# A change to a kernel

A Trainium2 kernel in raw Bass. Each change is traced through the code before it is run; then its result is given, and at the end why.

## The inputs

From the reference program:

~~~python
D_MODEL = 1024
BATCH = 1
SEQ = 256
DEPTH = 1
HEAD_DIM = 64
MIX_WIDTH = D_MODEL
A_HEADS = (MIX_WIDTH // 2) // HEAD_DIM
A_KV_HEADS = 2
B_HEADS = (MIX_WIDTH - A_HEADS * HEAD_DIM) // HEAD_DIM
B_KV_HEADS = 2
A_W = A_HEADS * HEAD_DIM
A_KV_W = A_KV_HEADS * HEAD_DIM
B_W = B_HEADS * HEAD_DIM
B_KV_W = B_KV_HEADS * HEAD_DIM
IN_WIDTH = A_W + 2 * A_KV_W + B_W + 2 * B_KV_W
Q_BLOCK = 128
WINDOW = 128
GRID_W = 64
ROPE_THETA = 10000.0
REL_BUCKETS = 32
REL_MAX_DIST = 128
N_GROUPS = 4
EXPERTS_PER_GROUP = 8
TOP_K = 2
D_EXPERT = D_MODEL // 2
EPS = 1e-6
NEG_INF = -1e30
kernel_name = "hymba_axial_window_hmoe_encoder"
_drawn_inputs = setup_inputs
def setup_inputs(seed: int = 0) -> dict:
    key = jax.random.key(seed)
    ks = jax.random.split(key, 20)
    L, D, F = DEPTH, D_MODEL, D_EXPERT
    G, E = N_GROUPS, EXPERTS_PER_GROUP
    nrm = lambda k, shape, scale: jax.random.normal(k, shape, jnp.float32) * scale
    return {
        "x": nrm(ks[0], (BATCH, SEQ, D), 1.0),
        "norm1_g": 1.0 + nrm(ks[1], (L, D), 0.02),
        "w_in": nrm(ks[2], (L, D, IN_WIDTH), D ** -0.5),
        "qn_g": 1.0 + nrm(ks[3], (L, HEAD_DIM), 0.02),
        "kn_g": 1.0 + nrm(ks[4], (L, HEAD_DIM), 0.02),
        "sink": nrm(ks[5], (L, B_HEADS), 0.5),
        "rel_bias": nrm(ks[6], (REL_BUCKETS, B_HEADS), 0.5),
        "gnorm_a": 1.0 + nrm(ks[7], (L, A_W), 0.02),
        "gnorm_b": 1.0 + nrm(ks[8], (L, B_W), 0.02),
        "w_o": nrm(ks[9], (L, MIX_WIDTH, D), MIX_WIDTH ** -0.5),
        "norm2_g": 1.0 + nrm(ks[10], (L, D), 0.02),
        "w_group": nrm(ks[11], (L, D, G), D ** -0.5),
        "b_group": nrm(ks[12], (L, G), 0.01),
        "w_expert": nrm(ks[13], (L, D, G * E), D ** -0.5),
        "b_expert": nrm(ks[14], (L, G * E), 0.01),
        "w_gate": nrm(ks[15], (L, G, E, D, F), D ** -0.5),
        "w_up": nrm(ks[16], (L, G, E, D, F), D ** -0.5),
        "w_down": nrm(ks[17], (L, G, E, F, D), F ** -0.5),
        "final_g": 1.0 + nrm(ks[18], (D,), 0.02),
    }
def setup_inputs(seed=0):
    import zlib
    import numpy as np
    out = dict(_drawn_inputs(seed))
    spreads = {}
    factors = {'kn_g': 4.1,
     'sink': 8.0,
     'gnorm_a': 9.588,
     'gnorm_b': 10.763,
     'b_group': 26.473,
     'b_expert': 34.55,
     'final_g': 8.332,
     'norm2_g': 4.556}
    for name, (base, spread) in spreads.items():
        noise = np.random.default_rng([zlib.crc32(name.encode()), seed]).standard_normal(out[name].shape)
        drawn = base * np.exp(spread * noise) if base else spread * noise
        out[name] = __import__('jax').numpy.asarray(drawn.astype(out[name].dtype))
    for name, factor in factors.items():
        out[name] = (out[name] * factor).astype(out[name].dtype)
    return out
~~~

## The kernel

This version passes the check below. Parts that the changes do not touch are left out, as marked.

~~~python
from contextlib import ExitStack
import numpy as np
import concourse.bass as bass
from concourse import mybir
F32 = mybir.dt.float32
I32 = mybir.dt.int32
BF16 = mybir.dt.bfloat16
ALU = mybir.AluOpType
ACT = mybir.ActivationFunctionType
AX_X = mybir.AxisListType.X
P = 128
D = 1024
S = 256
TT = S // P
HD = 64
KC = D // P
IN_W = 1536
WINDOW = 128
BUCKETS = 32
GRID_W = 64
GROUPS, PER_GROUP = 4, 8
EXPERTS = GROUPS * PER_GROUP
F = D // 2
FC = F // P
EPS = 1e-6
NEG = -1e30
CAP = 64
PAIRS = EXPERTS // 2
SLOT = 4096
RING = 9
FIRST_FILL = 5
BODY = 3
TRIPS = (PAIRS - 1) // BODY
LAST_DOWN = FIRST_FILL + 6 * (PAIRS - 1) + 4
C_ID, C_UP, C_ONE, C_IOTA = 0, 128, 256, 384
C_COS = C_IOTA + CAP
C_SIN = C_COS + TT * HD
C_ORD = C_SIN + TT * HD
C_ALL = C_ORD + 8
def shape_constants():
    c = np.zeros((P, C_ALL), np.float32)
    c[:, C_ID:C_ID + P] = np.eye(P)
    c[:, C_UP:C_UP + P] = np.triu(np.ones((P, P)), 1)
    c[:, C_ONE:C_ONE + P] = 1.0
    c[:, C_IOTA:C_IOTA + CAP] = np.arange(1, CAP + 1)
    half = HD // 2
    inv = np.float32(10000.0) ** (-np.arange(0, half, 2, dtype=np.float32) / np.float32(half))
    row = np.repeat(np.arange(S // GRID_W), GRID_W).astype(np.float32)[:, None] * inv
    col = np.tile(np.arange(GRID_W), S // GRID_W).astype(np.float32)[:, None] * inv
    ang = np.concatenate([row, row, col, col], -1).reshape(TT, P, HD).transpose(1, 0, 2)
    sign = np.tile(np.repeat(np.array([-1.0, 1.0], np.float32), half // 2), 2)
    c[:, C_COS:C_COS + TT * HD] = np.cos(ang).reshape(P, -1)
    c[:, C_SIN:C_SIN + TT * HD] = (np.sin(ang) * sign).reshape(P, -1)
    c[:, C_ORD:C_ORD + 8] = np.arange(8, 0, -1)
    rel = 2 * P - 1 - np.arange(4 * P)
    n = np.abs(rel)
    nb = BUCKETS // 2
    far = nb // 2 + (np.log(np.maximum(n, 1).astype(np.float32) / np.float32(nb // 2))
                     / np.float32(np.log(WINDOW / (nb // 2))) * np.float32(nb - nb // 2)).astype(np.int32)
    bucket = np.where(rel > 0, nb, 0) + np.where(n < nb // 2, n, np.minimum(far, nb - 1))
    onehot = (np.arange(BUCKETS)[:, None] == bucket[None, :]).astype(np.float32)
    return c, onehot
def bcast(ap, axis, n):
    v = ap.unsqueeze(axis)
    shape = list(v.shape)
    shape[axis] = n
    return v.broadcast_to(shape)
def fill_slot(f):
    return f % RING
def fill_count(f):
    return f // RING + (0 if f % RING < 3 else 1)
def build_encoder(nc, x, norm1_g, w_in, qn_g, kn_g, sink, rel_bias, gnorm_a, gnorm_b, w_o, norm2_g,
                  w_group, b_group, w_expert, b_expert, w_gate, w_up, w_down, final_g, consts, onehot, out):
    bias_line = nc.dram_tensor("bias_line", [8, 4 * P], F32, kind="Internal").ap()
# ... lines 75 to 78 left out
    gate_e = w_gate[0].rearrange("g e (p c) f -> (g e) p (c f)", p=P)
    up_e = w_up[0].rearrange("g e (p c) f -> (g e) p (c f)", p=P)
    down_e = w_down[0].rearrange("g e (c p) d -> (g e) p c d", p=P)
    with ExitStack() as ctx:
        def sb(name, cols, dt=F32, parts=P):
            return ctx.enter_context(nc.sbuf_tensor(name, [parts, cols], dt))
        def sem(name):
            return ctx.enter_context(nc.semaphore(name))
        ring = sb("ring", RING * SLOT)
        h = sb("h", TT * D)[:].rearrange("p (t d) -> p t d", t=TT)
        region_x = sb("region_x", 2048)
# ... lines 90 to 103 left out
        order8 = cst[:, C_ORD:C_ORD + 8]
        slots = [ring[:, s * SLOT:(s + 1) * SLOT] for s in range(RING)]
        w_in_sb = ring[:, 0:KC * IN_W].rearrange("p (c n) -> p c n", c=KC)
        w_o_sb = ring[:, 3 * SLOT:5 * SLOT].rearrange("p (c n) -> p c n", c=KC)
        early = slots[3]
        bias_sb = early[:, 0:3072].rearrange("p (h j) -> p h j", h=8)
        rope_c = early[:, 3072:3328].rearrange("p (a t d) -> p a t d", a=2, t=TT)
# ... lines 111 to 117 left out
        o_junk = g2b[:, 768:1024].bitcast(BF16)
        xT = region_x[:].rearrange("p (c t) -> p c t", c=KC)
        o_sb = region_x[:].rearrange("p (t d) -> p t d", t=TT)
        hTr = region_x[:].rearrange("p (c t) -> p c t", c=KC)
        xgT = region_x[:, 0:1024].rearrange("p (c s) -> p c s", c=KC)
        y_slots = region_x[:, 1024:2048]
        qk = region_q[:].rearrange("p (t b d) -> p t b d", t=TT, b=20)
# ... lines 125 to 131 left out
        qkT = region_t[:].rearrange("p (b t) -> p b t", b=10)
        hn = region_t[:, 0:2048].rearrange("p (t c k) -> p t c k", t=TT, c=KC)
        v_sb = region_v[:].rearrange("p (t h d) -> p t h d", t=TT, h=4)
        probs = region_p[:].rearrange("p (b l k) -> p b l k", b=2, l=4)
# ... lines 136 to 142 left out
        gT = sb("gT", 24)
        router_w = region_t[:, 2048:2048 + KC * 36].rearrange("p (c n) -> p c n", c=KC)
        router_b = sb("router_b", 36)
        sink_b = sb("sink_b", 8)
# ... lines 147 to 161 left out
        sso = stat[:, 192:196].rearrange("p (g t) -> p g t", g=2)
        ro = stat[:, 196:200].rearrange("p (g t) -> p g t", g=2)
        ss2, rstd2 = stat[:, 200:202], stat[:, 202:204]
        ssf, rstdf = stat[:, 204:206], stat[:, 206:208]
        at = [0]
        def scratch(n):
            at[0] += n
            return region_p[:, at[0] - n:at[0]]
        logits = scratch(TT * 36).rearrange("p (t n) -> p t n", t=TT)
        gmax, gsum, gw, top = scratch(TT), scratch(TT), scratch(TT), scratch(TT)
        m1, m2, e2, w1, w2 = (scratch(TT) for _ in range(5))
        g_off = scratch(TT * 4).rearrange("p (t n) -> p t n", t=TT)
        g_exp = scratch(TT * 4).rearrange("p (t n) -> p t n", t=TT)
        g_hot = scratch(TT * 4).rearrange("p (t n) -> p t n", t=TT)
        el_masked = scratch(TT * 32)
        el, first_e, hot1, hot2, w8, eq8 = (scratch(TT * 8).rearrange("p (t n) -> p t n", t=TT) for _ in range(6))
        chosen = scratch(TT * 32).rearrange("p (t e) -> p t e", t=TT)
        over_max = scratch(1)
        ps = [ctx.enter_context(nc.psum_tensor(f"bank{b}", [P, 512], F32)) for b in range(8)]
        GATE, UP, GD0, GD1, TR, PW, SC0, SC1 = range(8)
        consts_in, x_in, small_in, line_stored, bias_in, gain_in = map(sem, ("consts_in", "x_in", "small_in", "line_stored", "bias_in", "gain_in"))
        x1_in, onehot_in, g2_in, final_g_in, router_in, router_w_in = map(sem, ("x1_in", "onehot_in", "g2_in", "final_g_in", "router_in", "router_w_in"))
        w_in_in = [sem(f"w_in_in{c}") for c in range(KC)]
        last_down_in = [sem(f"last_down_in{c}") for c in range(FC)]
        slot_in = [sem(f"slot_in{s}") for s in range(RING)]
        gains_turned, line_ready, line_cut, line_masked = map(sem, ("gains_turned", "line_ready", "line_cut", "line_masked"))
        x_turned, xT_ready, ssx_ready, rstd1_ready = map(sem, ("x_turned", "xT_ready", "ssx_ready", "rstd1_ready"))
        qkv_done, qkv_cut, rope_tables, squared, ssq_ready, rq_ready, roped, k_roped = map(sem, ("qkv_done", "qkv_cut", "rope_tables", "squared", "ssq_ready", "rq_ready", "roped", "k_roped"))
        qk_turned, qkT_ready, scored, max_ready, sink_ready, probs_ready, sink_done = map(sem, ("qk_turned", "qkT_ready", "scored", "max_ready", "sink_ready", "probs_ready", "sink_done"))
        probs_turned, probsT_dve, probsT_act, weighted_v, o_ready = map(sem, ("probs_turned", "probsT_dve", "probsT_act", "weighted_v", "o_ready"))
        sso_ready, ro_ready, mix_turned, mixT_ready, projected, h_added = map(sem, ("sso_ready", "ro_ready", "mix_turned", "mixT_ready", "projected", "h_added"))
        ss2_ready, rstd2_ready, hn_ready, h_turned, hTr_act, hTr_dve, routed, gexp_ready, e2_ready, router_ready = map(
            sem, ("ss2_ready", "rstd2_ready", "hn_ready", "h_turned", "hTr_act", "hTr_dve", "routed", "gexp_ready", "e2_ready", "router_ready"))
        gexp_asked, e2_asked, chosen_ready, ranked, flag_ready = map(sem, ("gexp_asked", "e2_asked", "chosen_ready", "ranked", "flag_ready"))
        k_squared, ssk_ready, hg_ready = map(sem, ("k_squared", "ssk_ready", "hg_ready"))
        dve_chain, pool_chain = sem("dve_chain"), sem("pool_chain")
        pick_ready, gathered, picks_turned, xg_act, xg_dve = map(sem, ("pick_ready", "gathered", "picks_turned", "xg_act", "xg_dve"))
        gate_done, up_done, silu_done, act_done, act_turned, hT_ready = map(sem, ("gate_done", "up_done", "silu_done", "act_done", "act_turned", "hT_ready"))
        down_done, y_ready, place_ready, scattered, sc_free = map(sem, ("down_done", "y_ready", "place_ready", "scattered", "sc_free"))
        ov_turned, ov_nT, ov_free, ov_in, ov_gu, ov_silu, ov_act, ov_act_turned, ov_hT, ov_y, ov_added = map(
            sem, ("ov_turned", "ov_nT", "ov_free", "ov_in", "ov_gu", "ov_silu", "ov_act", "ov_act_turned", "ov_hT", "ov_y", "ov_added"))
        ssf_ready, rstdf_ready, out_ready, stored = map(sem, ("ssf_ready", "rstdf_ready", "out_ready", "stored"))
        KV, QB, QA = range(3)
        STEPS = [(g, jg, qt) for g in (1, 0) for qt in range(TT) for jg in range(2)]
        def landed(eng, f_base, f_const):
            eng.wait_ge(slot_in[fill_slot(f_const)], 16 * fill_count(f_const) + 32 * f_base)
        block = ctx.enter_context(nc.Block())
        @block.sync
        def _(sp):
            sp.dma_start(cst[:], consts).then_inc(consts_in, 16)
            for t, arrived in enumerate((x_in, x1_in)):
                sp.dma_start(h[:, t, :], x_t[t]).then_inc(arrived, 16)
            sp.dma_start(gain_rows[0:8, :], norm1_g.rearrange("l (c p) -> (l c) p", p=P)).then_inc(gain_in, 16)
            sp.dma_start(gain_rows[8:12, :], gnorm_a.rearrange("l (c p) -> (l c) p", p=P)).then_inc(gain_in, 16)
            sp.dma_start(gain_rows[12:16, :], gnorm_b.rearrange("l (c p) -> (l c) p", p=P)).then_inc(gain_in, 16)
            sp.dma_start(gain_rows[16:24, :], norm2_g.rearrange("l (c p) -> (l c) p", p=P)).then_inc(gain_in, 16)
            for c in range(KC):
                if c == 3:
                    sp.wait_ge(line_stored, 16)
# ... lines 221 to 224 left out
            def load(pair, m, fill):
                s = fill_slot(fill)
                src = (gate_e, up_e, down_e)[m // 2]
                e = 2 * pair + m % 2
                if m // 2 == 2:
                    dst = slots[s].rearrange("p (c d) -> p c d", c=FC)
                    one = src[bass.ds(e, 1)].rearrange("a p c d -> (a p) c d")
                else:
                    dst = slots[s]
                    one = src[bass.ds(e, 1)].rearrange("a p n -> (a p) n")
                sp.dma_start(dst, one).then_inc(slot_in[s], 16)
            def wait_used(pair, m):
                back = 6 * pair + m - RING
                prev, what = (pair - 2, m - 3 + 6) if m < 3 else (pair - 1, m - 3)
                done = (gate_done, up_done, down_done)[what // 2]
                sp.wait_ge(done, (prev + 1) * (2 if what // 2 == 2 else 1))
            for pair in range(1 + BODY):
                for m in range(6):
                    fill = FIRST_FILL + 6 * pair + m
                    back = fill - RING
                    if pair == 1 and m == 1:
# ... lines 246 to 254 left out
                    load(pair, m, fill)
                if pair == 1:
                    break
            for pair in range(1, 1 + BODY):
                for m in range(6):
                    fill = FIRST_FILL + 6 * pair + m
                    back = fill - RING
                    if pair == 1 and m == 0:
                        continue
                    if back < FIRST_FILL:
                        sp.wait_ge(projected, 8)
                    else:
                        wait_used(pair, m)
                    load(pair, m, fill)
            def refill(trip, j, matrices):
                for m in matrices:
                    pair = trip * BODY + (1 + j)
                    wait_used(pair, m)
                    load(pair, m, FIRST_FILL + 6 * (1 + j) + m)
            with sp.Fori(1, TRIPS - 1) as trip:
                for j in range(BODY):
                    refill(trip, j, range(6))
            for j in range(BODY - 1):
                refill(TRIPS - 1, j, range(6))
            refill(TRIPS - 1, BODY - 1, range(4))
            wait_used(PAIRS - 1, 4)
            wait_used(PAIRS - 1, 5)
            for c in range(FC):
                for a in range(2):
                    sp.dma_start(slots[fill_slot(LAST_DOWN + a)][:, c * D:(c + 1) * D], down_e[2 * (PAIRS - 1) + a][:, c]).then_inc(last_down_in[c], 16)
            sp.wait_ge(flag_ready, 1)
            over = sp.value_load(over_flag[0:1, 0:1], min_val=0, max_val=1)
            with sp.If(over > 0):
                sp.wait_ge(down_done, 2 * PAIRS)
                with sp.Fori(0, EXPERTS) as e:
                    sp.wait_ge(ov_free, e + 1)
                    sp.dma_start(slots[0], gate_e[bass.ds(e, 1)].rearrange("a p n -> (a p) n")).then_inc(ov_in, 16)
                    sp.dma_start(slots[1], up_e[bass.ds(e, 1)].rearrange("a p n -> (a p) n")).then_inc(ov_in, 16)
                    sp.dma_start(slots[2].rearrange("p (c d) -> p c d", c=FC),
                                 down_e[bass.ds(e, 1)].rearrange("a p c d -> (a p) c d")).then_inc(ov_in, 16)
                sp.wait_ge(ov_in, 48 * EXPERTS)
            for t in range(TT):
                sp.wait_ge(out_ready, t + 1)
                sp.dma_start(out_t[t], final_out[:, t, :]).then_inc(stored, 16)
            sp.wait_ge(stored, 16 * TT)
        @block.gpsimd
        def _(pool):
            n = [0]
            def link(ins):
                n[0] += 1
                ins.then_inc(pool_chain, 1)
                pool.wait_ge(pool_chain, n[0])
            def rstd(dst, src, width, cols, ready):
                link(pool.tensor_scalar(dst, src, 1.0 / width, EPS, ALU.mult, ALU.add))
                pool.tensor_tensor(dst, dst, neg_half[:, 0:cols], ALU.pow).then_inc(ready, 1)
            pool.memset(neg_half, -0.5)
            pool.memset(v_sb[:, :, :, 64], 1.0)
# ... lines 312 to 349 left out
            for t in range(TT):
# ... lines 351 to 355 left out
                rstd(rq[t], ssq[t], HD, 8, rq_ready)
            for k, (g, t) in enumerate(((1, 0), (1, 1), (0, 0), (0, 1))):
                pool.wait_ge(sso_ready, k + 1)
                rstd(ro[:, g, t:t + 1], sso[:, g, t:t + 1], D // 2, 1, ro_ready)
            pool.wait_ge(g2_in, 16)
            pool.wait_ge(scored, 8)
            for t in range(TT):
                pool.wait_ge(ss2_ready, t + 1)
                rstd(rstd2[:, t:t + 1], ss2[:, t:t + 1], D, 1, rstd2_ready)
                pool.tensor_tensor(hn[:, t].rearrange("p c k -> p k c"), h[:, t, :].rearrange("p (k c) -> p k c", c=KC),
                                   g2b[:].rearrange("p (k c) -> p k c", c=KC), ALU.mult).then_inc(hg_ready, 1)
            for t in range(TT):
                pool.wait_ge(ssf_ready, t + 1)
                rstd(rstdf[:, t:t + 1], ssf[:, t:t + 1], D, 1, rstdf_ready)
        @block.scalar
        def _(act):
# ... lines 372 to 390 left out
            act.wait_ge(rstd1_ready, 1)
            def cut(t, n, bank):
                r1, r8 = rstd1[:, t:t + 1], rstd1_8[:, t:t + 1]
                if n == KV:
                    both = ps[bank][:].rearrange("p (g w h d) -> p w g h d", g=2, w=2, h=2)
                    keys = qk[:, t].rearrange("p (g b) d -> p g b d", g=2)[:, :, 8:10, :]
                    vals = v_sb[:, t].rearrange("p (g h) d -> p g h d", g=2)[:, :, :, 0:64]
                    act.activation(keys, both[:, 0], ACT.Copy, scale=r1)
                    last = act.activation(vals, both[:, 1], ACT.Copy, scale=r1)
                else:
                    b0, scale = (10, r8) if n == QB else (0, r1)
                    dst = qk[:, t, b0:b0 + 8, :].rearrange("p (j g) d -> p g j d", g=2)
                    last = act.activation(dst, ps[bank][:].rearrange("p (g j d) -> p g j d", g=2, j=4), ACT.Copy, scale=scale)
                last.then_inc(qkv_cut, 1)
            act.wait_ge(qkv_done, 1)
# ... lines 406 to 427 left out
            def cut_probs(s):
                act.wait_ge(probs_turned, 2 * s + 2)
                if s >= 2:
                    act.wait_ge(weighted_v, s - 1)
                act.activation(probsT[:, s % 2, 1], ps[5][:].rearrange("p (l q) -> p l q", l=4), ACT.Copy).then_inc(probsT_act, 1)
            def square_o(g, t, k):
                act.wait_ge(o_ready, k)
                w = o_sb[:, t, 512 * g:512 * g + 512]
                if (g, t) != (1, 0):
                    act.wait_ge(sso_ready, 2 * (1 - g) + t)
                act.activation(o_junk, w, ACT.Square, accum_out=sso[:, g, t:t + 1]).then_inc(sso_ready, 1)
# ... lines 439 to 462 left out
            act.activation(h_junk, h[:, 0, :], ACT.Square, accum_out=ss2[:, 0:1]).then_inc(ss2_ready, 1)
            for k, (t, b) in enumerate(((0, 0), (0, 1), (1, 0))):
                act.wait_ge(h_turned, k + 1)
                act.activation(hTr[:, 4 * b:4 * b + 4, t * P:(t + 1) * P], ps[4 + 2 * t + b][:].rearrange("p (c t) -> p c t", c=4),
# ... lines 467 to 479 left out
            act.dma_start(final_gb, final_g.partition_broadcast(P)).then_inc(final_g_in, 16)
            def gathered_out(i):
                act.wait_ge(gathered, 2 * i + 1)
                act.activation(xgT[:, 0:4, :], ps[GD0][:].rearrange("p (c s) -> p c s", c=4), ACT.Copy).then_inc(xg_act, 1)
            def silu(i):
                act.wait_ge(gate_done, i + 1)
                if not isinstance(i, int) or i > 0:
                    act.wait_ge(act_done, i)
                act.activation(silu_sb, ps[GATE][:], ACT.Silu).then_inc(silu_done, 1)
            def down_out(i):
                act.wait_ge(scattered, 4 * i + 4)
                for half in range(2):
                    act.wait_ge(down_done, 2 * i + 1 + half)
                    act.activation(y_slots[:, 512 * half:512 * half + 512], ps[GD0 + half][:], ACT.Copy).then_inc(y_ready, 1)
# ... lines 494 to 510 left out
            for t in range(TT):
                act.wait_ge(sc_free, 4 * (PAIRS - 1) + 2 * t + 4)
                act.activation(final_out[:, t, :], h[:, t, :], ACT.Square, accum_out=ssf[:, t:t + 1]).then_inc(ssf_ready, 1)
        @block.vector
        def _(dve):
            n = [0]
            def link(ins):
                n[0] += 1
                ins.then_inc(dve_chain, 1)
                dve.wait_ge(dve_chain, n[0])
# ... lines 521 to 557 left out
            def cut_probs(s):
                dve.wait_ge(probs_turned, 2 * s + 1)
                if s >= 2:
                    dve.wait_ge(weighted_v, s - 1)
                dve.tensor_copy(probsT[:, s % 2, 0], ps[4][:].rearrange("p (l q) -> p l q", l=4)).then_inc(probsT_dve, 1)
            def outputs(s):
# ... lines 564 to 576 left out
                last.then_inc(o_ready, 1)
            def mix_out(g, t, k, bank=7):
                dve.wait_ge(mix_turned, k)
                dve.tensor_tensor(mixT[:, 1 - g, t], ps[bank][:].rearrange("p (c t) -> p c t", c=4),
                                  bcast(gT[:, 8 + 4 * g:12 + 4 * g], 2, P), ALU.mult).then_inc(mixT_ready, 1)
            def add_projection(g, t, half, k, bank):
                dve.wait_ge(projected, k)
                if g == 0:
                    dve.wait_ge(h_added, 4)
                part = h[:, t, 512 * half:512 * half + 512]
                dve.scalar_tensor_tensor(part, ps[bank][:], ro[:, g, t:t + 1], part, ALU.mult, ALU.add).then_inc(h_added, 1)
            def turn_out(k, t):
                dve.wait_ge(qk_turned, k)
                dve.tensor_copy(qkT[:, 0:4, t * P:(t + 1) * P], ps[7][:].rearrange("p (b t) -> p b t", b=4)).then_inc(qkT_ready, 1)
# ... lines 591 to 673 left out
            def first_of(hot, source, value):
                if value is None:
                    link(dve.tensor_scalar(eq8, source, 0.0, None, ALU.is_equal))
                else:
                    link(dve.tensor_tensor(eq8, source, bcast(value, 2, 8), ALU.is_equal))
                link(dve.tensor_tensor(eq8, eq8, bcast(order8, 1, TT), ALU.mult))
                link(dve.tensor_reduce(top, eq8, AX_X, ALU.max))
                link(dve.tensor_tensor(hot, eq8, bcast(top, 2, 8), ALU.is_equal))
# ... lines 682 to 709 left out
            def picks(i):
                r1 = rank1[:, :, bass.ds(2 * i, 2)]
                wt = weight[:, :, bass.ds(2 * i, 2)]
                to = pick.rearrange("p t (a s) -> p t a s", a=2)
                to_w = pick_w.rearrange("p t (a s) -> p t a s", a=2)
                return r1, wt, to, to_w
            def make_picks(i, chain_at):
                r1, wt, to, to_w = picks(i)
                dve.tensor_tensor(to, bcast(bcast(iota1, 1, 2), 1, TT), bcast(r1, 3, CAP), ALU.is_equal).then_inc(dve_chain, 1)
                dve.wait_ge(dve_chain, chain_at)
                dve.tensor_tensor(to_w, to, bcast(wt, 3, CAP), ALU.mult).then_inc(pick_ready, 1)
            def gathered_out(i):
                dve.wait_ge(gathered, 2 * i + 2)
                dve.tensor_copy(xgT[:, 4:8, :], ps[GD1][:].rearrange("p (c s) -> p c s", c=4)).then_inc(xg_dve, 1)
            def hT_out(i):
                dve.wait_ge(act_turned, i + 1)
                dve.tensor_copy(hT, ps[TR][:].rearrange("p (c s) -> p c s", c=FC)).then_inc(hT_ready, 1)
            def product(i):
                dve.wait_ge(silu_done, i + 1)
                dve.wait_ge(up_done, i + 1)
                dve.tensor_tensor(act_sb, silu_sb, ps[UP][:], ALU.mult).then_inc(act_done, 1)
            def add_outputs(i):
                for k in range(4):
                    dve.wait_ge(scattered, 4 * i + k + 5)
                    part = h[:, k // 2, 512 * (k % 2):512 * (k % 2) + 512]
                    dve.tensor_tensor(part, part, ps[SC0 + k % 2][:], ALU.add).then_inc(sc_free, 1)
            def places_out(i):
                dve.wait_ge(picks_turned, i + 1)
                dve.wait_ge(scattered, 4 * i + 4)
                dve.tensor_copy(place_w, ps[PW][:, 0:256]).then_inc(place_ready, 1)
            make_picks(0, n[0] + 1)
            n[0] += 1
            dve.engine_nop().then_inc(sc_free, 2)
            dve.tensor_scalar(weight_over, rank1[:, :, 0:32], float(CAP), None, ALU.is_gt)
            link(dve.tensor_reduce(over_max, ps[1][0:P, 64:96], AX_X, ALU.max))
            dve.tensor_tensor(weight_over, weight_over, weight[:, :, 0:32], ALU.mult)
            dve.tensor_scalar(over_flag[0:1, 0:1], over_max[0:1, :], float(CAP), None, ALU.is_gt).then_inc(flag_ready, 1)
            gathered_out(0)
            dve.wait_ge(picks_turned, 1)
            make_picks(1, n[0] + 1)
            n[0] += 1
            product(0)
            places_out(0)
            base = n[0]
            with dve.Fori(0, TRIPS) as trip:
                for j in range(BODY):
                    i = trip * BODY + (1 + j)
                    gathered_out(i)
                    hT_out(trip * BODY + j)
                    dve.wait_ge(picks_turned, i + 1)
                    make_picks(trip * BODY + (2 + j), trip * BODY + (base + j + 1))
                    product(i)
                    add_outputs(trip * BODY + j)
                    places_out(i)
            n[0] = base + BODY * TRIPS
            hT_out(PAIRS - 1)
            add_outputs(PAIRS - 1)
            over = dve.value_load(over_flag[0:1, 0:1], min_val=0, max_val=1)
            with dve.If(over > 0):
                ov_nT_sb = slots[3].rearrange("p (c t) -> p c t", c=16)
                for t in range(TT):
                    dve.wait_ge(ov_turned, t + 1)
                    for b in range(2):
                        last = dve.tensor_copy(ov_nT_sb[:, 4 * b:4 * b + 4, t * P:(t + 1) * P],
                                               ps[5 + b][:].rearrange("p (c t) -> p c t", c=4))
                    last.then_inc(ov_nT, 1)
                dve.engine_nop().then_inc(ov_free, 1)
                with dve.Fori(0, EXPERTS) as e:
                    for t in range(TT):
                        dve.wait_ge(ov_silu, e * TT + (t + 1))
                        dve.scalar_tensor_tensor(act_sb, silu_sb, weight_over[:, t, bass.ds(e, 1)], ps[1][:],
                                                 ALU.mult, ALU.mult).then_inc(ov_act, 1)
                        dve.wait_ge(ov_act_turned, e * TT + (t + 1))
                        dve.tensor_copy(hT, ps[2][:].rearrange("p (c s) -> p c s", c=FC)).then_inc(ov_hT, 1)
                        dve.wait_ge(ov_y, e * TT + (t + 1))
                        for half in range(2):
                            part = h[:, t, 512 * half:512 * half + 512]
                            last = dve.tensor_tensor(part, part, ps[3 + half][:], ALU.add)
                        last.then_inc(ov_added, 1)
# ... lines 789 to 795 left out
        def _(pe):
# ... lines 797 to 800 left out
            pe.transpose(ps[6][:, 0:24], gain_rows[0:24, :], ident[0:24, 0:24]).then_inc(gains_turned, 1)
            def turn(dst, srcs, done):
                for k, src in enumerate(srcs):
                    last = pe.transpose(dst[:, k * P:k * P + src.shape[0]], src, ident[0:src.shape[0], 0:src.shape[0]])
                last.then_inc(done, 1)
            pe.wait_ge(x_in, 16)
            for b in range(2):
# ... lines 808 to 811 left out
            for b in range(2):
                turn(ps[6 + b], [h[:, 1, c * P:(c + 1) * P] for c in range(4 * b, 4 * b + 4)], x_turned)
            def qkv(t, n, c, bank):
                if n == KV:
                    cols = w_in_sb[:, c, 512:1536].rearrange("p (g w) -> p g w", w=256)[:, 0::3, :]
                else:
                    cols = w_in_sb[:, c, 768:1280] if n == QB else w_in_sb[:, c, 0:512]
                return pe.matmul(ps[bank][:], xT[:, c, t * P:(t + 1) * P], cols, start=(c == 0), stop=(c == KC - 1))
            pe.wait_ge(xT_ready, 4)
            for c in range(KC):
                pe.wait_ge(w_in_in[c], 16)
                qkv(0, KV, c, 0)
                qkv(1, KV, c, 1)
                last = qkv(0, QB, c, 2)
            last.then_inc(qkv_done, 1)
            for c in range(KC):
                last = qkv(1, QB, c, 3)
            last.then_inc(qkv_done, 1)
            def global_q(t, chunks):
                for c in chunks:
                    last = qkv(t, QA, c, 7)
                if c == KC - 1:
                    last.then_inc(qkv_done, 1)
            def pair_cols(t, b):
                return qk[:, t, 2 * b:2 * b + 2, :].rearrange("p a d -> p (a d)")
            def scores(s):
                g, jg, qt = STEPS[s]
# ... lines 839 to 853 left out
            def turn_probs(s):
                pe.wait_ge(probs_ready, s + 1)
                for kt in range(TT):
                    if s >= 1:
                        pe.wait_ge((probsT_dve, probsT_act)[kt], s)
                    for l in range(4):
                        last = pe.transpose(ps[4 + kt][:, l * P:(l + 1) * P], probs[:, s % 2, l, kt * P:(kt + 1) * P], ident)
                    last.then_inc(probs_turned, 1)
            def weigh_v(s):
                g, jg, qt = STEPS[s]
                pe.wait_ge(probsT_dve, s + 1)
                pe.wait_ge(probsT_act, s + 1)
                if s >= 1:
                    pe.wait_ge(o_ready, s)
                for l in range(4):
                    for kt in range(TT):
                        last = pe.matmul(ps[6][:, 65 * l:65 * l + 65], probsT[:, s % 2, kt, l, :],
                                         v_sb[:, kt, 2 * g + l // 2, :], start=(kt == 0), stop=(kt == TT - 1))
                last.then_inc(weighted_v, 1)
            def turn_mix(g, t, bank):
                pe.wait_ge(o_ready, 4 * (1 - g) + 2 * t + 2)
                turn(ps[bank], [o_sb[:, t, 512 * g + c * P:512 * g + (c + 1) * P] for c in range(4)], mix_turned)
            def project(g, t, half, bank):
                for c in range(4 * g, 4 * g + 4):
                    last = pe.matmul(ps[bank][:], mixT[:, 1 - g, t, c - 4 * g, :], w_o_sb[:, c, 512 * half:512 * half + 512],
                                     start=(c == 4 * g), stop=(c == 4 * g + 3))
                last.then_inc(projected, 1)
                return last
            pe.wait_ge(qkv_cut, 3)
            turn(ps[4], [pair_cols(0, b) for b in range(5, 9)], qk_turned)
# ... lines 884 to 938 left out
            def turn_h(t, b):
                pe.wait_ge(h_added, 5 + 2 * t + b)
                turn(ps[4 + 2 * t + b], [h[:, t, c * P:(c + 1) * P] for c in range(4 * b, 4 * b + 4)], h_turned)
            def router_logits(t, chunks):
                for c in chunks:
                    last = pe.matmul(ps[2][:, 36 * t:36 * t + 36], hTr[:, c, t * P:(t + 1) * P], router_w[:, c, :],
                                     start=(c == 0), stop=(c == KC - 1))
                return last
            turn_h(0, 0)
            turn_h(0, 1)
# ... lines 949 to 951 left out
            pe.wait_ge(router_ready, 1)
            router_logits(0, range(KC))
            turn_h(1, 1)
            pe.wait_ge(hTr_act, 3)
# ... lines 956 to 959 left out
            pe.matmul(ps[1][:, 0:32], upper, chosen[:, 0, :], start=True, stop=True)
            pe.matmul(ps[1][:, 32:64], upper, chosen[:, 1, :], start=True, stop=False)
            pe.matmul(ps[1][:, 32:64], ones, chosen[:, 0, :], start=False, stop=True)
            pe.matmul(ps[1][:, 64:96], ones, chosen[:, 0, :], start=True, stop=False)
            pe.matmul(ps[1][:, 64:96], ones, chosen[:, 1, :], start=False, stop=True).then_inc(ranked, 1)
            def gather(i):
                pe.wait_ge(pick_ready, i + 1)
                for b in range(2):
                    for c in range(4):
                        for t in range(TT):
                            last = pe.matmul(ps[GD0 + b][:, c * P:(c + 1) * P], hn[:, t, 4 * b + c, :], pick[:, t, :],
                                             start=(t == 0), stop=(t == TT - 1))
                    last.then_inc(gathered, 1)
                if not isinstance(i, int) or i > 0:
                    pe.wait_ge(place_ready, i)
                for t in range(TT):
                    last = pe.transpose(ps[PW][:, t * P:(t + 1) * P], pick_w[:, t, :], ident)
                last.then_inc(picks_turned, 1)
            def up_or_gate(bank, slot_a, slot_b):
                for c in range(KC):
                    for a, s in enumerate((slot_a, slot_b)):
                        last = pe.matmul(ps[bank][64 * a:64 * a + 64, :], xgT[:, c, 64 * a:64 * a + 64],
                                         slots[s][:, c * F:(c + 1) * F], start=(c == 0), stop=(c == KC - 1))
                return last
            def gates_and_ups(i, trip, f):
                pe.wait_ge(xg_act, i + 1)
                pe.wait_ge(xg_dve, i + 1)
                for k, (bank, done) in enumerate(((GATE, gate_done), (UP, up_done))):
                    landed(pe, trip, f + 2 * k)
                    landed(pe, trip, f + 2 * k + 1)
                    last = up_or_gate(bank, fill_slot(f + 2 * k), fill_slot(f + 2 * k + 1))
                    last.then_inc(done, 1)
            def turn_act(i):
                pe.wait_ge(act_done, i + 1)
                for c in range(FC):
                    last = pe.transpose(ps[TR][:, c * P:(c + 1) * P], act_sb[:, c * P:(c + 1) * P], ident)
                last.then_inc(act_turned, 1)
            def down(i, trip, f):
                pe.wait_ge(hT_ready, i + 1)
                landed(pe, trip, f + 4)
                landed(pe, trip, f + 5)
                for half in range(2):
                    for c in range(FC):
                        for a in range(2):
                            w = slots[fill_slot(f + 4 + a)]
                            last = pe.matmul(ps[GD0 + half][64 * a:64 * a + 64, :], hT[:, c, 64 * a:64 * a + 64],
                                             w[:, c * D + 512 * half:c * D + 512 * half + 512],
                                             start=(c == 0), stop=(c == FC - 1))
                    last.then_inc(down_done, 1)
            def scatter(i):
                pe.wait_ge(y_ready, 2 * i + 2)
                pe.wait_ge(place_ready, i + 1)
                for k in range(4):
                    pe.wait_ge(sc_free, 4 * i + k + 1)
                    last = pe.matmul(ps[SC0 + k % 2][:], place_w[:, (k // 2) * P:(k // 2 + 1) * P],
                                     y_slots[:, 512 * (k % 2):512 * (k % 2) + 512], start=True, stop=True)
                    last.then_inc(scattered, 1)
                return last
            pe.wait_ge(hn_ready, 2)
            gather(0)
            gates_and_ups(0, 0, FIRST_FILL)
            pe.nop().then_inc(scattered, 4)
            with pe.Fori(0, TRIPS) as trip:
                for j in range(BODY):
                    i = trip * BODY + (1 + j)
                    before = trip * BODY + j
                    f = FIRST_FILL + 6 * (1 + j)
                    gather(i)
                    turn_act(before)
                    pe.wait_ge(xg_act, i + 1)
                    pe.wait_ge(xg_dve, i + 1)
                    down(before, trip, f - 6)
                    gates_and_ups(i, trip, f)
                    scatter(before)
            turn_act(PAIRS - 1)
            pe.wait_ge(hT_ready, PAIRS)
            for c in range(FC):
                pe.wait_ge(last_down_in[c], 32)
                for half in range(2):
                    for a in range(2):
                        last = pe.matmul(ps[GD0 + half][64 * a:64 * a + 64, :], hT[:, c, 64 * a:64 * a + 64],
                                         slots[fill_slot(LAST_DOWN + a)][:, c * D + 512 * half:c * D + 512 * half + 512],
                                         start=(c == 0), stop=(c == FC - 1))
                    if c == FC - 1:
                        last.then_inc(down_done, 1)
            scatter(PAIRS - 1)
            pe.wait_ge(flag_ready, 1)
            over = pe.value_load(over_flag[0:1, 0:1], min_val=0, max_val=1)
            with pe.If(over > 0):
                ov_nT_sb = slots[3].rearrange("p (c t) -> p c t", c=16)
                for t in range(TT):
                    if t:
                        pe.wait_ge(ov_nT, t)
                    else:
                        pe.wait_ge(sc_free, 4 * PAIRS + 2)
                    for b in range(2):
                        for c in range(4):
                            last = pe.transpose(ps[5 + b][:, c * P:(c + 1) * P], hn[:, t, 4 * b + c, :], ident)
                    last.then_inc(ov_turned, 1)
                pe.wait_ge(ov_nT, TT)
                with pe.Fori(0, EXPERTS) as e:
                    pe.wait_ge(ov_in, e * 48 + 48)
                    for t in range(TT):
                        for bank in range(2):
                            for c in range(KC):
                                last = pe.matmul(ps[bank][:], ov_nT_sb[:, c, t * P:(t + 1) * P],
                                                 slots[bank][:, c * F:(c + 1) * F], start=(c == 0), stop=(c == KC - 1))
                        last.then_inc(ov_gu, 1)
                        pe.wait_ge(ov_act, e * TT + (t + 1))
# ... lines 1069 to 1072 left out
                        for half in range(2):
                            for c in range(FC):
                                last = pe.matmul(ps[3 + half][:], hT[:, c, :],
                                                 slots[2][:, c * D + 512 * half:c * D + 512 * half + 512],
                                                 start=(c == 0), stop=(c == FC - 1))
                        last.then_inc(ov_y, 1)
# ... lines 1079 to 1081 left out
_INS = ["x", "norm1_g", "w_in", "qn_g", "kn_g", "sink", "rel_bias", "gnorm_a", "gnorm_b", "w_o", "norm2_g",
        "w_group", "b_group", "w_expert", "b_expert", "w_gate", "w_up", "w_down", "final_g"]
def kernel(**inputs):
    import numpy as _np
    import concourse.bacc as _bacc
    from concourse import mybir as _mybir
    from concourse.bass_utils import run_bass_kernel_spmd as _run
    nc = _bacc.Bacc("TRN2", target_bir_lowering=False, num_devices=1)
    arrays, args = {}, []
    consts, onehot = shape_constants()
    every = [(n, inputs[n]) for n in _INS] + [("consts", consts), ("onehot", onehot)]
    for name, value in every:
        a = _np.ascontiguousarray(value)
        arrays[f"in_{name}_dram"] = a
        args.append(nc.dram_tensor(f"in_{name}_dram", a.shape, _mybir.dt.from_np(a.dtype), kind="ExternalInput").ap())
    out = nc.dram_tensor("out_dram", (1, S, D), F32, kind="ExternalOutput").ap()
    build_encoder(nc, *args, out)
    r = _run(nc, [arrays], core_ids=[0])
    return r.results[0]["out_dram"]
~~~

## The check

Each version is built for the chip and then run in the instruction-level simulator with its race detector on. The run must end, and the outputs must be finite and agree with the reference within bounds. A version can fail by a data race, a semaphore race, a deadlock, NaN or inf, wrong values, a read of memory that it has not written, or a refusal by the build. The simulator fills memory that was never written with NaN and refuses most reads of bytes that still belong to an earlier tile.

## Change 1, to the kernel above

~~~diff
--- before.py
+++ after.py
@@ -31,6 +31,8 @@
 FIRST_FILL = 5
 BODY = 3
 TRIPS = (PAIRS - 1) // BODY
+LAST_UP = FIRST_FILL + 6 * (PAIRS - 1) + 2
+LAST_PIECES = 4
 LAST_DOWN = FIRST_FILL + 6 * (PAIRS - 1) + 4
 C_ID, C_UP, C_ONE, C_IOTA = 0, 128, 256, 384
 C_COS = C_IOTA + CAP
@@ -183,6 +185,7 @@
         x1_in, onehot_in, g2_in, final_g_in, router_in, router_w_in = map(sem, ("x1_in", "onehot_in", "g2_in", "final_g_in", "router_in", "router_w_in"))
         w_in_in = [sem(f"w_in_in{c}") for c in range(KC)]
         last_down_in = [sem(f"last_down_in{c}") for c in range(FC)]
+        last_up_in = [sem(f"last_up_in{c}") for c in range(LAST_PIECES)]
         slot_in = [sem(f"slot_in{s}") for s in range(RING)]
         gains_turned, line_ready, line_cut, line_masked = map(sem, ("gains_turned", "line_ready", "line_cut", "line_masked"))
         x_turned, xT_ready, ssx_ready, rstd1_ready = map(sem, ("x_turned", "xT_ready", "ssx_ready", "rstd1_ready"))
@@ -276,7 +279,13 @@
                     refill(trip, j, range(6))
             for j in range(BODY - 1):
                 refill(TRIPS - 1, j, range(6))
-            refill(TRIPS - 1, BODY - 1, range(4))
+            refill(TRIPS - 1, BODY - 1, range(2))
+            wait_used(PAIRS - 1, 2)
+            wait_used(PAIRS - 1, 3)
+            for c in range(LAST_PIECES):
+                cols = slice(c * SLOT // LAST_PIECES, (c + 1) * SLOT // LAST_PIECES)
+                for a in range(2):
+                    sp.dma_start(slots[fill_slot(LAST_UP + a)][:, cols], up_e[2 * (PAIRS - 1) + a][:, cols]).then_inc(last_up_in[c], 16)
             wait_used(PAIRS - 1, 4)
             wait_used(PAIRS - 1, 5)
             for c in range(FC):
@@ -751,17 +760,26 @@
             product(0)
             places_out(0)
             base = n[0]
-            with dve.Fori(0, TRIPS) as trip:
+            def pair_step(trip, j):
+                i = trip * BODY + (1 + j)
+                gathered_out(i)
+                hT_out(trip * BODY + j)
+                dve.wait_ge(picks_turned, i + 1)
+                make_picks(trip * BODY + (2 + j), trip * BODY + (base + j + 1))
+                product(i)
+                add_outputs(trip * BODY + j)
+                places_out(i)
+            with dve.Fori(0, TRIPS - 1) as trip:
                 for j in range(BODY):
-                    i = trip * BODY + (1 + j)
-                    gathered_out(i)
-                    hT_out(trip * BODY + j)
-                    dve.wait_ge(picks_turned, i + 1)
-                    make_picks(trip * BODY + (2 + j), trip * BODY + (base + j + 1))
-                    product(i)
-                    add_outputs(trip * BODY + j)
-                    places_out(i)
-            n[0] = base + BODY * TRIPS
+                    pair_step(trip, j)
+            for j in range(BODY - 1):
+                pair_step(TRIPS - 1, j)
+            n[0] = base + BODY * TRIPS - 1
+            gathered_out(PAIRS - 1)
+            hT_out(PAIRS - 2)
+            add_outputs(PAIRS - 2)
+            places_out(PAIRS - 1)
+            product(PAIRS - 1)
             hT_out(PAIRS - 1)
             add_outputs(PAIRS - 1)
             over = dve.value_load(over_flag[0:1, 0:1], min_val=0, max_val=1)
@@ -981,14 +999,12 @@
                         last = pe.matmul(ps[bank][64 * a:64 * a + 64, :], xgT[:, c, 64 * a:64 * a + 64],
                                          slots[s][:, c * F:(c + 1) * F], start=(c == 0), stop=(c == KC - 1))
                 return last
-            def gates_and_ups(i, trip, f):
+            def products(i, trip, f, bank, done):
                 pe.wait_ge(xg_act, i + 1)
                 pe.wait_ge(xg_dve, i + 1)
-                for k, (bank, done) in enumerate(((GATE, gate_done), (UP, up_done))):
-                    landed(pe, trip, f + 2 * k)
-                    landed(pe, trip, f + 2 * k + 1)
-                    last = up_or_gate(bank, fill_slot(f + 2 * k), fill_slot(f + 2 * k + 1))
-                    last.then_inc(done, 1)
+                landed(pe, trip, f)
+                landed(pe, trip, f + 1)
+                up_or_gate(bank, fill_slot(f), fill_slot(f + 1)).then_inc(done, 1)
             def turn_act(i):
                 pe.wait_ge(act_done, i + 1)
                 for c in range(FC):
@@ -1017,20 +1033,37 @@
                 return last
             pe.wait_ge(hn_ready, 2)
             gather(0)
-            gates_and_ups(0, 0, FIRST_FILL)
+            products(0, 0, FIRST_FILL, GATE, gate_done)
+            products(0, 0, FIRST_FILL + 2, UP, up_done)
             pe.nop().then_inc(scattered, 4)
-            with pe.Fori(0, TRIPS) as trip:
+            def pair_step(trip, j):
+                i = trip * BODY + (1 + j)
+                before = trip * BODY + j
+                f = FIRST_FILL + 6 * (1 + j)
+                gather(i)
+                turn_act(before)
+                pe.wait_ge(xg_act, i + 1)
+                pe.wait_ge(xg_dve, i + 1)
+                down(before, trip, f - 6)
+                products(i, trip, f, GATE, gate_done)
+                return i, before, f
+            with pe.Fori(0, TRIPS - 1) as trip:
                 for j in range(BODY):
-                    i = trip * BODY + (1 + j)
-                    before = trip * BODY + j
-                    f = FIRST_FILL + 6 * (1 + j)
-                    gather(i)
-                    turn_act(before)
-                    pe.wait_ge(xg_act, i + 1)
-                    pe.wait_ge(xg_dve, i + 1)
-                    down(before, trip, f - 6)
-                    gates_and_ups(i, trip, f)
+                    i, before, f = pair_step(trip, j)
+                    products(i, trip, f + 2, UP, up_done)
                     scatter(before)
+            for j in range(BODY):
+                i, before, f = pair_step(TRIPS - 1, j)
+                if j < BODY - 1:
+                    products(i, TRIPS - 1, f + 2, UP, up_done)
+                    scatter(before)
+            scatter(PAIRS - 2)
+            for c in range(KC):
+                pe.wait_ge(last_up_in[c * LAST_PIECES // KC], 32)
+                for a in range(2):
+                    last = pe.matmul(ps[UP][64 * a:64 * a + 64, :], xgT[:, c, 64 * a:64 * a + 64],
+                                     slots[fill_slot(LAST_UP + a)][:, c * F:(c + 1) * F], start=(c == 0), stop=(c == KC - 1))
+            last.then_inc(up_done, 1)
             turn_act(PAIRS - 1)
             pe.wait_ge(hT_ready, PAIRS)
             for c in range(FC):
~~~

### Trace

1. The hunks, in order.
- Constants: `LAST_UP = FIRST_FILL + 6 * (PAIRS - 1) + 2`, `LAST_PIECES = 4`.
- Semaphores: four `last_up_in`.
- Sync engine: the last refill covers m = 0, 1. The up matrices of pair 15 arrive as 8 DMAs of 1024 columns on `last_up_in`.
- Vector: the loop becomes `pair_step`, with 4 trips plus 2 unrolled steps plus a hand-written last step. That last step has no `make_picks`, and `product` comes after `add_outputs` and `places_out`.
- TensorE: `gates_and_ups` becomes `products`, one bank per call.
- TensorE: 4 trips plus 3 unrolled steps. In the last step `scatter(14)` runs before the up matmuls, which wait per piece into `ps[UP]`.

2. Constants. PAIRS = 16 and TRIPS = 5. LAST_UP = 5 + 90 + 2 = 97, so its slots are 97 % 9 = 7 and 98 % 9 = 8. LAST_DOWN = 99 gives slots 0 and 1. A piece is 4096 / 4 = 1024 columns, which is two chunks of F = 512. `c * LAST_PIECES // KC` maps c = 0..7 to pieces 0,0,1,1,2,2,3,3, so each chunk lies inside the piece waited for. The source `up_e[30 + a][:, cols]` is [128, 1024] and matches the destination. Both new names are bound before use.

3. Is each slot free when overwritten? `wait_used(15, 2)` has prev = 13, what = 5, so it waits `down_done >= 28`. Slot 7 last held fill 88 = 5 + 6*13 + 5, the second down matrix of pair 13. That is the right reader. `wait_used(15, 3)` has prev = 14, what = 0, so it waits `gate_done >= 15`. Slot 8 last held fill 89 = 5 + 6*14, the first gate matrix of pair 14. The following waits for m = 4 and 5 ask for gate_done 15 and up_done 15; slots 0 and 1 held fills 90 and 91 (pair 14, m = 1 and 2). Those are right too.

4. Can a partial DMA count satisfy a wait? Each `last_up_in[c]` gets two DMAs of 16, and TensorE waits for 32, the full total. The Trainium skill's account of the DMA semaphore says an intermediate value does not tell which bytes landed, but the full count does. Here 32 can be met only when both have finished, and pieces do not share a semaphore.

5. Do the `slot_in` counts still agree? The only fills that left `slot_in` are 97 and 98. The last `landed` calls are for the gates of pair 15: trip = 4, f = 23, slot 5, `fill_count(23)` = 3, so 48 + 128 = 176. Slot 5 gets fills 5, 14, ..., 95, which is 11 loads, 176. Fill 96 in slot 6 likewise has 11 loads. Nothing printed waits on slots 7 or 8 after pair 14's last use. For `down(14, 4, 17)`, `landed(4, 21)` names slot 3, count 2 + 1 = 3: 176. Fill 93 in slot 3 is within loads 12, 21, ..., 93, which is 10 from that sequence. The count therefore has to include fill 3, or a first load of that slot.
   
6. Correction to step 5's last figure: `fill_count` adds 1 for slots 3 to 8, so slots 3 and 4 are expected to have an earlier increment (`w_o_sb` occupies slots 3 and 4; the lines issuing it are left out). This expression and these loads are unchanged by the diff: trip 4, j = 2 gave the same wait before. Fill 93 belongs to pair 14, still issued by `refill(TRIPS - 1, 1, range(6))`, so the total reached is the same.

7. Vector chain and picks. `make_picks` runs for 0, 1, then 2..13 in the loop (12 steps), then 14 and 15 in the two unrolled steps: 16 in all. `gather(15)` waits `pick_ready >= 16`, which is met. The chain waits run from base + 1 to base + 14; with trip = 4, j = 1 it is 12 + base + 2 = base + 14. `n[0] = base + 15 - 1` agrees, so any later `link` counts correctly. The removed call was for index 16, whose pick no `gather` reads. Its companion wait `picks_turned >= 16` survives in `places_out(15)`.

8. TensorE counts. gate_done: 1 + 12 + 3 = 16. up_done: 1 + 12 + 2 + 1 = 16. Scatters: 0..11 in the loop, 12 and 13 unrolled, then 14 and 15. `scattered` after `scatter(14)` is 4 + 60 = 64.

9. Does the reordered last step deadlock? TensorE after the gates of pair 15 enters `scatter(14)`: `y_ready >= 30`, `place_ready >= 15`, and sc_free 57, 58, 59, 60. After `add_outputs(13)` sc_free is 2 + 56 = 58, so k = 0 and 1 proceed and scattered reaches 62. Vector is then in `add_outputs(14)`, waiting 61, 62, 63, 64. It raises sc_free to 59 and 60, which releases k = 2 and 3. Vector needs only gathered 32 and act_turned 15 to get there, both issued earlier on TensorE. Had `product(15)` stayed first, it would have waited for up_done 16 behind `scatter(14)`; the diff moves it after. Then `places_out(15)` waits picks_turned 16 and scattered 64, both met. `product(15)` waits silu_done 16 and up_done 16, which the pieces supply.

10. What of ScalarE? Its loop body is among the left-out lines 494 to 510. The printed helpers need, for `silu(15)`, gate_done 16 and act_done 15; for `down_out(14)`, scattered 60 and down_done 30. All of these are produced before TensorE blocks in `scatter(14)`, so either order of the two helpers works. The final waits, sc_free 64 and 66, match 2 + 64 = 66.

11. Is the `ps[UP]` rewrite ordered against `product(14)`'s read? `turn_act(14)` waits `act_done >= 15`, and `product(14)` increments it on the very instruction that reads the bank. The new matmuls follow it. Two halves a = 0, 1 with interleaved starts write partitions 0–63 and 64–127; per the Trainium skill's PSUM page, a `first_mm` clears only the bank in the quadrants written, so the second start leaves the first group's bits alone.

12. Other shared storage in the last step. xgT was awaited inside `products(15, ...)`, and no later gather overwrites it; `y_slots` is columns 1024:2048, disjoint from xgT's 0:1024. `down_out(15)` waits scattered 64, so `scatter(14)` has read `y_slots`. `place_w` is rewritten after that same 64. `act_sb` is rewritten by `product(15)` after up_done 16, which follows `turn_act(14)` on TensorE; matmuls complete in program order by the skill's TensorE page. GD0 and GD1 get pair 15's down sums only after `scatter(14)` saw y_ready 30, so ScalarE has emptied them.

13. Early hazard: Vector reads `ps[1][0:P, 64:96]` for `over_max`, and pair 0's up matmuls write bank 1. `products(0, ...)` still waits `xg_dve >= 1`, and `gathered_out(0)` comes after the flag instruction, which itself follows a linked wait on that read. The order holds.

14. Overflow branch. The sync engine overwrites slots 0 to 2 after down_done 32, and those slots' last readers are done by then. Vector's write of slot 3 waits `ov_turned`, behind `sc_free >= 66`. Four more semaphores bring the printed list to about 122.

15. Weighing. No fault was found. The riskiest new access is the DMA into slots 7 and 8 beside the split wait, closed by `wait_used(PAIRS - 1, 2)`, `wait_used(PAIRS - 1, 3)` and `pe.wait_ge(last_up_in[...], 32)`. The riskiest reorder is `scatter(14)` before the up matmuls, closed by `add_outputs(PAIRS - 2)` standing ahead of `product(PAIRS - 1)`. The unseen ScalarE loop leaves a small remainder. The version is expected to pass.

Verdict before the run: it passes the check (chance of passing: 91 in 100).

### Result

The version passed the check.

## Why change 1 passed

A near version deadlocked:

~~~text
DeadlockException: Deadlock detected!
simulate(): machine quiescent with 45 timeline(s) still parked — deadlock:
  core 0 I-1112: parked on SemWait { wait: SyncWait { sync_type: semaphore, id: 197, ant_name: Some("up_done"), wait_mode: sem_ge_reg, wait_value: None, wait_reg: Some("DVE_tmp_1094") }, receive_overhead_ns: 7 }
  core 0 I-2326: parked on SemWait { wait: SyncWait { sync_type: semaphore, id: 206, ant_name: Some("sc_free"), wait_mode: sem_ge_imm, wait_value: Some(59), wait_reg: None }, receive_overhead_ns: 29 }
[cut]
~~~

From that version to this one:

~~~diff
--- before.py
+++ after.py
@@ -761,15 +761,24 @@
             places_out(0)
             base = n[0]
-            with dve.Fori(0, TRIPS) as trip:
+            def pair_step(trip, j):
+                i = trip * BODY + (1 + j)
+                gathered_out(i)
+                hT_out(trip * BODY + j)
+                dve.wait_ge(picks_turned, i + 1)
+                make_picks(trip * BODY + (2 + j), trip * BODY + (base + j + 1))
+                product(i)
+                add_outputs(trip * BODY + j)
+                places_out(i)
+            with dve.Fori(0, TRIPS - 1) as trip:
                 for j in range(BODY):
-                    i = trip * BODY + (1 + j)
-                    gathered_out(i)
-                    hT_out(trip * BODY + j)
-                    dve.wait_ge(picks_turned, i + 1)
-                    make_picks(trip * BODY + (2 + j), trip * BODY + (base + j + 1))
-                    product(i)
-                    add_outputs(trip * BODY + j)
-                    places_out(i)
-            n[0] = base + BODY * TRIPS
+                    pair_step(trip, j)
+            for j in range(BODY - 1):
+                pair_step(TRIPS - 1, j)
+            n[0] = base + BODY * TRIPS - 1
+            gathered_out(PAIRS - 1)
+            hT_out(PAIRS - 2)
+            add_outputs(PAIRS - 2)
+            places_out(PAIRS - 1)
+            product(PAIRS - 1)
             hT_out(PAIRS - 1)
             add_outputs(PAIRS - 1)
~~~

The riskiest point is TensorE's last step, where `scatter(PAIRS - 2)` now stands before the up matmuls that raise `up_done` to 16. The rule comes from the code: each queue waits in order, so Vector must finish `add_outputs(PAIRS - 2)` without needing that `up_done`.

After `add_outputs(13)`, `sc_free` is 2 + 56 = 58. `scatter(14)` passes its waits for 57 and 58, then needs 59 for k = 2. Vector adds 59 on seeing `scattered` 61, which k = 0 already supplied. In this version `add_outputs(PAIRS - 2)` and `places_out(PAIRS - 1)` precede `product(PAIRS - 1)`, so the chain completes and the up matmuls follow.

The near version kept Vector's full loop over `TRIPS`, with `product(i)` ahead of `add_outputs(trip * BODY + j)`. In its final step Vector waits for `up_done`, while TensorE waits inside the scatter before those matmuls. The message shows both ends: I-2326 parked on `sc_free` 59, and I-1112 parked on `up_done` through a Vector register. The register's value is not printed; 16 is likely.

The split load is safe because each `last_up_in` wait takes the full 32 of two DMAs.

The trace in hindsight. The forecast was right. Step 9 decided it: it took `sc_free` to 58, blocked `scatter(14)` at 59, and said that `product(15)` in front would have waited for `up_done` behind that scatter, which is the near version's deadlock. Recounted, the slots 7 and 8, the waits for 28 and 15, the 176 totals, `base + 14`, `scattered` 64, `sc_free` 66 and the 122 semaphores all agree. Step 6 leaned on left-out loads for the first increment of slot 3, and step 10 on ScalarE's left-out loop; the pass settles both doubts for the simulator. A chip run is not run.

To carry over. When one engine's last iteration is peeled so that it signals two results in a new order, check that the engine consuming them waits in an order that lets it return the credits needed in between, counting the semaphore at the first blocked step.
